# A change to a kernel

A Trainium2 kernel in raw Bass. Each change is traced through the code before it is run; then its result is given, and at the end why.

## The inputs

From the reference program:

~~~python
D_MODEL = 1024
BATCH = 1
SEQ = 1024
DEPTH = 1
GRID_W = 64
CTX_LEN = 256
A_HEADS = 4
A_DQK = 128
A_DV = 256
A_QK_WIDTH = A_HEADS * A_DQK
A_WIDTH = A_HEADS * A_DV
MLSTM_CHUNK = 128
SHORT_CONV_W = 5
B_GROUPS = 4
B_WIDTH = 1024
B_CHUNK = 128
ROWS_PER_CHUNK = B_CHUNK // GRID_W
D_FF = -(-(8 * D_MODEL) // (3 * 256)) * 256
N_MOD = 6
EPS = 1e-6
IN_SIZES = (A_QK_WIDTH, A_QK_WIDTH, A_WIDTH, A_WIDTH, 4 * A_HEADS, B_WIDTH, B_WIDTH, D_MODEL, D_MODEL)
IN_WIDTH = sum(IN_SIZES)
IN_SPLITS = tuple(int(s) for s in np.cumsum(IN_SIZES)[:-1])
kernel_name = 'hybrid_mlstm_gmlp_diffusion_block'
_drawn_inputs = setup_inputs
def setup_inputs(seed: int = 0) -> dict:
    key = jax.random.key(seed)
    ks = jax.random.split(key, 24)
    L, D = DEPTH, D_MODEL
    def nrm(k, shape, scale):
        return jax.random.normal(k, shape, jnp.float32) * scale
    gate_i = nrm(ks[11], (L, 2, A_HEADS), 0.1)
    gate_f = jnp.linspace(3.0, 6.0, A_HEADS, dtype=jnp.float32) + nrm(ks[12], (L, 2, A_HEADS), 0.1)
    gate_b = jnp.stack([gate_i, gate_f], axis=2).reshape(L, 4 * A_HEADS)
    return {
        'x': nrm(ks[0], (BATCH, SEQ, D), 1.0),
        'c': nrm(ks[1], (BATCH, D), 1.0),
        'ctx': nrm(ks[2], (BATCH, CTX_LEN, D), 1.0),
        'c_ctx': nrm(ks[3], (D,), 1.0),
        'w_ada': nrm(ks[4], (L, D, N_MOD * D), 0.5 * D ** -0.5),
        'b_ada': nrm(ks[5], (L, N_MOD * D), 0.02),
        'norm1_g': 1.0 + nrm(ks[6], (L, D), 0.1),
        'norm2_g': 1.0 + nrm(ks[7], (L, D), 0.1),
        'w_in': nrm(ks[8], (L, D, IN_WIDTH), D ** -0.5),
        'conv_w': nrm(ks[9], (L, SHORT_CONV_W, 2 * A_QK_WIDTH), SHORT_CONV_W ** -0.5),
        'conv_b': nrm(ks[10], (L, 2 * A_QK_WIDTH), 0.02),
        'gate_b': gate_b,
        'head_g': 1.0 + nrm(ks[13], (L, A_HEADS, A_DV), 0.1),
        'vnorm_g': 1.0 + nrm(ks[14], (L, B_WIDTH), 0.1),
        'w_spatial': nrm(ks[15], (L, B_GROUPS, B_CHUNK, B_CHUNK), 0.5 * B_CHUNK ** -0.5),
        'b_spatial': 1.0 + nrm(ks[16], (L, B_GROUPS, B_CHUNK), 0.1),
        'w_pa': nrm(ks[17], (L, A_WIDTH, D), A_WIDTH ** -0.5),
        'w_pb': nrm(ks[18], (L, B_WIDTH, D), B_WIDTH ** -0.5),
        'w_out': nrm(ks[19], (L, D, D), D ** -0.5),
        'w_ff1': nrm(ks[20], (L, D, D_FF), D ** -0.5),
        'w_ff3': nrm(ks[21], (L, D, D_FF), D ** -0.5),
        'w_ff2': nrm(ks[22], (L, D_FF, D), D_FF ** -0.5),
        'final_g': 1.0 + nrm(ks[23], (D,), 0.1),
    }
def setup_inputs(seed=0):
    import zlib
    import numpy as np
    out = dict(_drawn_inputs(seed))
    spreads = {}
    factors = {'ctx': 6.6,
     'c_ctx': 3.809,
     'b_ada': 2.676,
     'norm1_g': 3.007,
     'conv_b': 64.0,
     'head_g': 5.695,
     'vnorm_g': 8.0,
     'b_spatial': 4.552,
     'norm2_g': 4.788}
    for name, (base, spread) in spreads.items():
        noise = np.random.default_rng([zlib.crc32(name.encode()), seed]).standard_normal(out[name].shape)
        drawn = base * np.exp(spread * noise) if base else spread * noise
        out[name] = __import__('jax').numpy.asarray(drawn.astype(out[name].dtype))
    for name, factor in factors.items():
        out[name] = (out[name] * factor).astype(out[name].dtype)
    return out
~~~

## The kernel

This version passes the check below. Parts that the changes do not touch are left out, as marked.

~~~python
from contextlib import ExitStack
import concourse.bass as bass
from concourse import mybir
F32 = mybir.dt.float32
F32R = mybir.dt.float32r
I32 = mybir.dt.int32
ALU = mybir.AluOpType
ACT = mybir.ActivationFunctionType
AX = mybir.AxisListType.X
ds = bass.ds
P = 128
D = 1024
KT = D // P
NLAT, NCTX = 1024, 256
LT, CT = NLAT // P, NCTX // P
TT = LT + CT
HALF = 512
HEADS, DQK, DV = 4, 128, 256
L = 128
DFF = 2816
CW = 256
# ... lines 22 to 27 left out
CQ, CK, CV, CO, CG, CU, CVB, CGA, CGB = 0, 512, 1024, 2048, 3072, 3088, 4112, 5136, 6160
NEG = -1.0e30
DVA = DV + 2
QSCALE = 0.25 * DQK ** -0.5
N_H, N_V, N_U, N_O = 0, 12, 16, 18
# ... lines 33 to 40 stand in the diff
OPENS = (True, True, True, False, False, False, True)
CLOSES = (False, True, False, False, True, True, True)
# ... lines 43 to 62 left out
KH = KT // 2
GATES, GB = 8, 16
RAW_F = 16 * GB + 32
FILL = (GATES - 1, GATES + 3)
# ... lines 67 to 86 left out
    def enter(self, i, per, before=0):
# ... lines 88 to 91 left out
def build(nc, x, c, ctx, c_ctx, w_ada, b_ada, norm1_g, norm2_g, w_in, conv_w, conv_b, gate_b, head_g,
# ... lines 93 to 96 left out
    ada_v, win_v = rows_first(w_ada), rows_first(w_in)
    pa_v, pb_v, wo_v = rows_first(w_pa), rows_first(w_pb), rows_first(w_out)
    f1_v, f3_v, f2_v = rows_first(w_ff1), rows_first(w_ff3), rows_first(w_ff2)
    ya_dram = nc.dram_tensor("ya_dram", [P, KT, NLAT], F32, kind="Internal").ap()
    yb_dram = nc.dram_tensor("yb_dram", [P, KT, NLAT], F32, kind="Internal").ap()
    g_dram = nc.dram_tensor("g_dram", [P, 2 * KT, NLAT], F32, kind="Internal").ap()
# ... lines 103 to 108 stand in the diff
    w_dram = nc.dram_tensor("w_dram", [P, DU, PRODUCTS, 2, HALF], F32, kind="Internal").ap()
    es = ExitStack()
    with es:
        def sb(name, shape, dt=F32, stack=es):
            return stack.enter_context(nc.sbuf_tensor(name, shape, dt))
# ... lines 114 to 132 left out
        with ExitStack() as sM:
            with ExitStack() as tmp:
                ada_raw = [[sb(f"ada_raw{h}_{k}", [P, 2, HALF], stack=tmp) for k in range(KH)] for h in range(2)]
            R_hi = sb("R_hi", [P, KT, NLAT], F32R, sM)
# ... lines 137 to 139 left out
            R_lo = sb("R_lo", [P, KT, NLAT], F32R, sM)
# ... lines 141 to 150 left out
            whi2 = sb("whi2", [P, 2, 8 * CW], F32R, sM)
# ... lines 152 to 154 left out
            wlo2 = sb("wlo2", [P, 2, 8 * CW], F32R, sM)
            with ExitStack() as sH:
                ctx_hi = sb("ctx_hi", [P, KT, NCTX], F32R, sH)
                ctx_lo = sb("ctx_lo", [P, KT, NCTX], F32R, sH)
                with ExitStack() as s0:
                    xtok = sb("xtok", [P, TT, D], stack=s0)
# ... lines 161 to 164 left out
                with ExitStack() as s1:
                    mask = sb("mask", [P, 2, L], stack=s1)
                    G5 = sb("G5", [P, 5, 8, TT], stack=s1)
                    nMB = sb("nMB", [P, 2, NLAT], stack=s1)
                    hc = sb("hc", [P, 5, 2, TT], stack=s1)
                    cwh = sb("cwh", [P, 2, 6], stack=s1)
                    hgh = sb("hgh", [P, 2], stack=s1)
# ... lines 172 to 179 stand in the diff
                    with ExitStack() as tmp:
                        gate_out32 = sb("gate_out32", [P, GN], stack=tmp)
                    Cst = sb("Cst", [P, 2, 2, DVA], stack=s1)
# ... lines 183 to 198 left out
            with ExitStack() as sU:
                with ExitStack() as s3:
                    V = sb("V", [P, LT, D], stack=s3)
# ... lines 202 to 240 left out
        with ExitStack() as sF:
# ... lines 242 to 291 left out
                T_hi.append(sb(f"T_hi{n}", [P, KH, HALF], F32R, sF))
                T_lo.append(sb(f"T_lo{n}", [P, KH, HALF], F32R, sF))
# ... lines 294 to 299 stand in the diff
        def xs_at(t):
            return xs[:, (t + LT // 2) % LT, :]
# ... lines 302 to 310 left out
        M_FILL = (((0, 1), 0, 0), ((2, 3), 0, 0), ((4,), 0, 1), ((5,), 0, 1), ((6,), 0, 1), ((4,), 1, 4), ((5,), 1, 4),
# ... lines 312 to 342 left out
            return h32[:, k % 3 * TT * P:(k % 3 + 1) * TT * P]
        def h_ctx(k):
# ... lines 345 to 350 stand in the diff
        def update_bank(j, d):
            bank = d if j == 1 else 2 + d
            return PM[:, bank * HALF:bank * HALF + DVA - 1]
# ... lines 354 to 358 left out
        consts = sem("consts")
# ... lines 360 to 363 left out
        ada_late = [sem(f"ada_late{n}") for n in range(2)]
        rows_zero = sem("rows_zero")
        raw_in = [sem(f"raw_in{k}") for k in range(2)]
        hi_done = sem("hi_done")
        w_ready = [sem(f"w_ready{k}") for k in range(2)]
        tile_done = sem("tile_done")
        slot_free = [sem(f"slot_free{s}") for s in range(2)]
# ... lines 371 to 382 left out
        adarow_ready = sem("adarow_ready")
        adacol_done = sem("adacol_done")
        h_ready = sem("h_ready")
        h_act = sem("h_act")
        h_hi = sem("h_hi")
        h_lo = sem("h_lo")
# ... lines 389 to 397 left out
        gcol_done = sem("gcol_done")
# ... lines 399 to 417 left out
        h_written = sem("h_written")
# ... lines 419 to 492 left out
        out_done = sem("out_done")
        eps_at, eps_half_at = rs[:, 3, 14:15], rs[:, 3, 15:16]
# ... lines 495 to 500 stand in the diff
        def _(sp):
            def load_modulation(half, k, landed):
# ... lines 503 to 510 left out
            def load(n, *sources):
                for half in range(2):
                    for view, col, width in sources:
                        sp.lower_ap_dma(view[:, 4 * half:4 * half + 4, ds(col, width)])
                    sp.wait_ge(w_ready[half], n + 1)
                    at = 0
                    for view, col, width in sources:
                        dst = raw[half][:, :].rearrange("p (k n) -> p k n", k=4)[:, :, at:at + width]
                        sp.dma_start(dst, view[:, 4 * half:4 * half + 4, ds(col, width)])\
                            .then_inc(raw_in[half], 16)
                        at += width
            def load_half(half, *sources):
                sp.wait_ge(w_ready[half], 1)
                at = 0
                for view, col, width in sources:
                    dst = raw[half][:, :].rearrange("p (k n) -> p k n", k=4)[:, :, at:at + width]
# ... lines 527 to 557 left out
            def load_rows(n, block_no):
                for half in range(2):
                    sp.lower_ap_dma(f2_v[:, ds(block_no * 2 + half, 1), :])
                    sp.wait_ge(w_ready[half], n + 1)
# ... lines 562 to 572 stand in the diff
                sp.dma_start(ya_dram[:, ds(h * 2, 2), :], sgo[:, :, :]).then_inc(spill, 16)
            sp.wait_ge(vecT, 1)
            sp.wait_ge(rows_ready, 1)
            load_half(0, (win_v, CQ, DQK), (win_v, CK, DQK))
# ... lines 577 to 589 stand in the diff
            spill_ya(HEADS - 1)
            load(N_V + 3, (win_v, CVB + 3 * CW, CW))
# ... lines 592 to 603 left out
            sp.wait_ge(spill, 16 * HEADS + 1)
# ... lines 605 to 727 left out
        def _(pool):
# ... lines 729 to 755 left out
            pool.wait_ge(h_lo, 2 * KT)
# ... lines 757 to 760 left out
            nc.gpsimd.memset(zer[:, :], 0.0).then_inc(consts, 1)
            nc.gpsimd.memset(ones[:, :], 1.0).then_inc(consts, 1)
            nc.gpsimd.memset(mpv[:, :], 0.0).then_inc(consts, 1)
            pool.wait_ge(gates_mm, len(GATE_MOVES))
            own.link(nc.gpsimd.memset(mask[:, :, :], 0.0))
            for d, sign in ((0, 1), (1, -1)):
                nc.gpsimd.affine_select(out=mask[:, d, :], in_=mask[:, d, :], compare_op=ALU.is_ge, fill=NEG,
                                        base=0, pattern=[[sign, L]], channel_multiplier=-sign)\
                    .then_inc(consts, 1)
            for pad in (slice(0, PAD), slice(PAD + NLAT, 2 * PAD + NLAT)):
# ... lines 771 to 777 stand in the diff
                pool.dma_start(m_dram[:, at].rearrange("o (h n) -> (o h) n", h=HEADS), rows).then_inc(gate_in, 16)
# ... lines 779 to 783 left out
            def weigh(h):
# ... lines 785 to 791 left out
                for d in range(2):
# ... lines 793 to 798 stand in the diff
                pool.wait_ge(nm_ready, h * 2 + 2)
                load_maxima(h + 1)
            weigh(HEADS - 1)
            pool.wait_ge(spill, 16 * HEADS + 1)
# ... lines 803 to 811 left out
            pool.wait_ge(tile_done, T_U)
# ... lines 813 to 930 left out
        def _(act):
            own = Chain(act, act_own)
            def split_hi(raw_at, buf, free=None, scaled=None, halves=(0, 1)):
                if free is not None:
                    act.wait_ge(tile_done, free)
                for half in halves:
                    if scaled is None:
                        act.wait_ge(raw_in[half], raw_at)
                    else:
                        act.wait_ge(w2_scaled, scaled + half)
                    nc.scalar.activation(whi[buf][:, half * 4 * CW:(half + 1) * 4 * CW], raw[half][:, :],
                                         ACT.Copy).then_inc(hi_done, 1)
# ... lines 943 to 973 left out
            for k in range(KT):
                if k == 3:
                    split_hi(32, A, halves=(1,))
                if k == KH:
                    act.wait_ge(ada_mm, KT)
                    nc.scalar.activation(mod_row_buf[1], mod_row_bank, ACT.Copy).then_inc(adarow_ready, 1)
# ... lines 980 to 982 left out
                if k % 2 == 1:
                    if k >= 3:
                        act.wait_ge(h_lo, 2 * (k - 3) + 1)
# ... lines 986 to 988 left out
                nc.scalar.activation(ctx_hi[:, k, :], xnT[:, k, 0:NCTX], ACT.Identity, scale=a1[:, 1, k:k + 1],
# ... lines 990 to 996 stand in the diff
            def kc_out(T):
# ... lines 998 to 1009 stand in the diff
                act.wait_ge(conv_done, h * 3 + (which + 1))
                nc.scalar.activation(dst, src, ACT.Tanh, scale=0.5).then_inc(th_done, 1)
            def weights_b(h):
                act.wait_ge(small_in, h * 32 + 32)
                act.wait_ge(qk_ready, h * 2 + 2)
                for d in range(2):
                    for t in range(LT):
                        at = slice(t * L, (t + 1) * L)
                        i = nc.scalar.activation(WB[:, d, at], nMB[:, d, at], ACT.Exp,
                                                 bias=hc[:, 3, d, CT + t:CT + t + 1])
                i.then_inc(wb_ready, 1)
            def weights_d(h):
                act.wait_ge(nm_ready, h * 2 + 2)
                for d in range(2):
                    for t in range(LT):
                        at = PAD + t * L
                        i = nc.scalar.activation(work[:, d, at:at + L], work[:, d, at:at + L], ACT.Exp,
                                                 bias=hc[:, 0, d, CT + t:CT + t + 1])
# ... lines 1028 to 1037 stand in the diff
                for n, t in enumerate((4, 3, 5, 2, 6, 1, 7, 0)):
                    act.wait_ge(h_written, h * 16 + (10 + n // 2 * 2))
# ... lines 1040 to 1045 left out
            nc.scalar.activation(frow[0:4, :], PM[64:68, GC:GC + TT * P], ACT.Copy).then_inc(f_copied, 1)
            nc.scalar.activation(frow[32:36, 0:NCTX], PM[96:100, GC + NCTX - 1:GC - 1:-1], ACT.Copy)\
# ... lines 1048 to 1102 stand in the diff
            for i in range(2):
                for t in range(LT):
                    if i == 0 and t == 2:
                        act.wait_ge(spill, 16 * HEADS + 1)
                    if t in (2, 5):
                        split_next(2 * i + t // 3 + (N_V + 2), 2 * (1 - i) + t // 3, T_V + LT if i else None)
                    act.wait_ge(tile_done, i * LT + (T_V + t + 1))
                    nc.scalar.activation(V[:, t, i * HALF:(i + 1) * HALF], held[0][t % 4], ACT.Gelu_apprx_tanh)\
                        .then_inc(slot_free[t % 4 // 2], 1)
                    if i == 1:
                        act.wait_ge(slot_free[t % 4 // 2], T_V // 2 + LT // 2 + t // 4 * 2 + t % 2 + 2)
# ... lines 1114 to 1116 left out
            for q in range(0, 4, 2):
                nc.scalar.activation(Tr_hi[:, q:q + 2, :], Tacc[:, q:q + 2, :], ACT.Copy).then_inc(sums_hi_d, 1)
            act.wait_ge(wspT_done, 1)
            nc.scalar.activation(wspT[:, :, :], PM[:, HALF:2 * HALF].rearrange("p (g t) -> p g t", g=4),
                                 ACT.Copy).then_inc(sums_hi_d, 1)
# ... lines 1122 to 1392 left out
        def _(dve):
# ... lines 1394 to 1406 left out
            def split_lo(n, buf, halves=(0, 1)):
                for half in halves:
                    at = slice(half * 4 * CW, (half + 1) * 4 * CW)
                    dve.wait_ge(hi_done, n * 2 + (half + 1))
                    v.tensor_tensor(wlo[buf][:, at], raw[half][:, :], whi[buf][:, at].bitcast(F32),
                                    ALU.subtract).then_inc(w_ready[half], 1)
            def split_lo_piece(n, buf, piece):
                half, at = piece // 4, slice(piece * CW, (piece + 1) * CW)
                dve.wait_ge(hi_done, n * 2 + (half + 1))
                i = v.tensor_tensor(wlo[buf][:, at], raw[half][:, piece % 4 * CW:(piece % 4 + 1) * CW],
                                    whi[buf][:, at].bitcast(F32), ALU.subtract)
                if piece % 4 == 3:
                    i.then_inc(w_ready[half], 1)
            def split_lo_half(n, buf, half):
                at = slice(half * 4 * CW, (half + 1) * 4 * CW)
                dve.wait_ge(hi_done, n * 2 + (half + 1))
                v.tensor_tensor(wlo[buf][:, at], raw[half][:, :], whi[buf][:, at].bitcast(F32), ALU.subtract)\
                    .then_inc(w_ready[half], 1)
# ... lines 1425 to 1484 left out
            for k in range(KT):
# ... lines 1486 to 1488 left out
                if k >= 3:
                    dve.wait_ge(h_lo, 2 * k - 4)
# ... lines 1491 to 1501 left out
                v.tensor_tensor(R_lo[:, k, :], h_lat(k), R_hi[:, k, :].bitcast(F32), ALU.subtract).then_inc(h_lo, 1)
                dve.wait_ge(h_ready, k + k // 2 + 2 if k % 2 == 0 else k + k // 2 + 2)
                dve.wait_ge(h_hi, 2 * k + 2)
                v.tensor_tensor(ctx_lo[:, k, :], h_ctx(k), ctx_hi[:, k, :].bitcast(F32), ALU.subtract)\
# ... lines 1506 to 1512 stand in the diff
                v.tensor_copy(cwh[:, 0, :].unsqueeze(2), taps[:, :, ds(h, 1)])
                own.link(v.tensor_copy(cwh[:, 1, :].unsqueeze(2), taps[:, :, ds(h + HEADS, 1)]))
            def conv(dst, src, which, width):
                own.link(v.tensor_scalar(dst, src[:, 0:width], cwh[:, which, 1:2], cwh[:, which, 0:1],
                                         ALU.mult, ALU.add))
                for m in range(1, TAPS):
                    i = v.scalar_tensor_tensor(out=dst, in0=src[:, m:m + width],
                                               scalar=cwh[:, which, m + 1:m + 2], in1=dst,
                                               op0=ALU.mult, op1=ALU.add)
                    if m < TAPS - 1:
# ... lines 1523 to 1529 stand in the diff
            dve.wait_ge(gate_in, 16 * 5)
            v.tensor_scalar(urow[0:4, :], PM[0:4, GC:GC + TT * P], gb[0:4, 0:1], None, ALU.add)
            v.tensor_scalar(urow[32:36, 0:NCTX], PM[32:36, GC + NCTX - 1:GC - 1:-1], gb[32:36, 0:1], None, ALU.add)
            own.link(v.tensor_scalar(urow[32:36, NCTX:], PM[32:36, GC + TT * P - 1:GC + NCTX - 1:-1],
                                     gb[32:36, 0:1], None, ALU.add))
            dve.wait_ge(f_copied, 3)
# ... lines 1536 to 1544 stand in the diff
            dve.wait_ge(consts, 7)
            for j in range(TT):
                at = slice(j * L, (j + 1) * L)
# ... lines 1548 to 1574 left out
            def tile_gates():
                dve.wait_ge(gcol_done, 1)
# ... lines 1577 to 1589 left out
                dve.wait_ge(consts, 14)
            def columns_of(h):
                v.tensor_copy(hc[:, :, :, :],
# ... lines 1593 to 1601 stand in the diff
                own.link(v.scalar_tensor_tensor(out=qT[:, :], in0=WB[:, 0, :], scalar=1.0, in1=qT[:, :],
# ... lines 1603 to 1609 left out
            def attend(h):
# ... lines 1611 to 1626 left out
                for j in range(TT):
                    for d in range(2):
                        if j == TT - 1:
                            continue
                        bank = update_bank(j, d)
                        dve.wait_ge(dc_done, h * 18 + (2 * j + d + 1))
                        if j == 0:
                            v.tensor_copy(Cst[:, d, 1, 0:DVA - 1], bank).then_inc(c_ready, 1)
                        else:
                            dve.wait_ge(c_ready, h * 18 + (2 * j + d - 1))
                            t = tile_of(d, j)
                            v.scalar_tensor_tensor(out=Cst[:, d, (j + 1) % 2, 0:DVA - 1],
                                                   in0=Cst[:, d, j % 2, 0:DVA - 1], scalar=hc[:, 4, d, t:t + 1],
                                                   in1=bank, op0=ALU.mult, op1=ALU.add).then_inc(c_ready, 1)
# ... lines 1641 to 1647 stand in the diff
                    dve.wait_ge(num_done, h * 16 + (2 * (j - CT) + 2))
# ... lines 1649 to 1652 left out
                    for d, t in ((0, t0), (1, t1)):
                        bank = PM[:, d * HALF:d * HALF + DV] if j % 2 else PD[d][:, 0:DV]
                        if j - CT < LT // 2:
                            v.tensor_scalar(Hh[:, t - CT, :], bank, den[:, 2, d:d + 1], None, ALU.mult)\
                                .then_inc(h_written, 1)
                        else:
# ... lines 1659 to 1682 stand in the diff
                columns_of(h)
                taps_of(h)
                dve.wait_ge(head_cols, h + 1)
# ... lines 1686 to 1692 stand in the diff
            for q in range(4):
# ... lines 1694 to 1705 left out
            dve.wait_ge(act_own, TT - 1 + HEADS * LT + LT)
# ... lines 1707 to 2084 left out
        def _(pe):
            mm = nc.tensor.matmul
            def ready(n, half):
                pe.wait_ge(w_ready[half], n + 2)
# ... lines 2089 to 2092 left out
            def channels(s, n, buf, m, hi, lo, dst=None, done=tile_done, ks=range(KT)):
                w = [q[buf][:, :].rearrange("p (k n) -> p k n", k=KT)[:, :, m * P:(m + 1) * P]
                     for q in (whi, wlo)]
                width = NCTX if hi is ctx_hi else HALF
                dst = PD[s] if dst is None else dst
                for k in ks:
                    if k % 4 == 0:
                        ready(n, k // 4)
                    for step, (wk, src) in enumerate(((w[0], hi), (w[0], lo), (w[1], hi))):
                        for e, part in enumerate(halves(src, k)):
                            i = mm(dst[:, e * HALF:e * HALF + width], wk[:, k, :], part,
                                   start=(k == 0 and step == 0), stop=(k == KT - 1 and step == 2))
                if ks[-1] == KT - 1:
                    i.then_inc(done, 1)
            def tokens(s, n, buf, hi, lo, tiles, wait=None):
                w = [q[buf][:, :].rearrange("p (k n) -> p k n", k=KT) for q in (whi, wlo)]
                for e, t in enumerate(tiles):
                    at = slice(t * P, (t + 1) * P)
                    for k in range(KT):
                        if k % 4 == 0:
                            ready(n, k // 4)
                        if wait is not None:
                            wait(k)
                        for step, (src, wk) in enumerate(((hi, w[0]), (hi, w[1]), (lo, w[0]))):
                            i = mm(PD[s][:, e * HALF:e * HALF + CW], src[:, k, at], wk[:, k, :],
                                   start=(k == 0 and step == 0), stop=(k == KT - 1 and step == 2))
                i.then_inc(tile_done, 1)
# ... lines 2120 to 2211 left out
            def gate_columns():
                pe.wait_ge(row_ready, 1)
                for t in range(TT):
                    mm(PM[:, 16 * t:16 * t + 16], gstk[:, t * P:(t + 1) * P], gsel[:, :], start=True, stop=True)
                mm(PM[:, 160:320], ones[:, :], dg[:, :, :, :].rearrange("p k r j -> p (k r j)"),
                   start=True, stop=True).then_inc(gcol_done, 1)
            def v_tile(i, t):
                pe.wait_ge(slot_free[t % 4 // 2], T_V // 2 + max(4 * i + t // 4 * 2 + t % 2, 1))
                w = [q[:, :, :].rearrange("p b (k n) -> p k b n", k=KT) for q in ((whi2, wlo2), (wo_hi2, wo_lo2))[i]]
                dst = held[0][t % 4].rearrange("p (b n) -> p b n", b=2)
                for k in range(KT):
# ... lines 2223 to 2225 left out
                    for step, (src, wk) in enumerate(((R_hi, w[0]), (R_hi, w[1]), (R_lo, w[0]))):
                        last = mm(dst, src[:, k, t * P:(t + 1) * P], wk[:, k, :, :],
                                  start=(k == 0 and step == 0), stop=(k == KT - 1 and step == 2))
                last.then_inc(tile_done, 1)
            def v_part(t, b, ks=range(KT)):
                if b == 0 and ks[0] == 0:
                    pe.wait_ge(slot_free[t // 2], T_V // 2 + 1)
                w = [q[:, b, :].rearrange("p (k n) -> p k n", k=KT) for q in (whi2, wlo2)]
                for k in ks:
                    if k % 4 == 0:
                        ready(N_V + b, k // 4)
                    for step, (src, wk) in enumerate(((R_hi, w[0]), (R_hi, w[1]), (R_lo, w[0]))):
                        last = mm(held[0][t][:, b * CW:(b + 1) * CW], src[:, k, t * P:(t + 1) * P], wk[:, k, :],
# ... lines 2239 to 2284 stand in the diff
                            continue
                        t = tile_of(d, j)
# ... lines 2287 to 2293 left out
                           start=True, stop=True).then_inc(dc_done, 1)
                    if j < CT:
# ... lines 2296 to 2302 stand in the diff
                    def past(d, bank, lat):
                        pe.wait_ge(c_ready, h * 18 + (2 * j + d - 1))
# ... lines 2305 to 2315 left out
                    else:
                        for d in range(2):
# ... lines 2318 to 2327 stand in the diff
                        for t in range(2):
                            v_part(t, 0, ks)
# ... lines 2330 to 2332 left out
                for m in range(2):
                    for t in range(LT):
# ... lines 2335 to 2340 stand in the diff
            head(HEADS - 1, last=True)
            def free(T):
                pe.wait_ge(slot_free[T % 2], T // 2 + 1)
# ... lines 2344 to 2349 left out
            pe.wait_ge(pm_free, 2 * HEADS + 2)
            pe.wait_ge(small_in, 32 * HEADS + 32)
# ... lines 2352 to 2354 left out
            def mod_sums():
                pe.wait_ge(sums_ready, 2)
                for q in range(4):
                    for n, part in enumerate((Tr_hi, Tr_lo)):
                        for e in range(2):
                            last = mm(PM[0:4, (2 + e) * HALF:(3 + e) * HALF], pick_r[:, q, :],
# ... lines 2361 to 2579 left out
~~~

## The check

Each version is built for the chip and then run in the instruction-level simulator with its race detector on. The run must end, and the outputs must be finite and agree with the reference within bounds. A version can fail by a data race, a semaphore race, a deadlock, NaN or inf, wrong values, a read of memory that it has not written, or a refusal by the build. The simulator fills memory that was never written with NaN and refuses most reads of bytes that still belong to an earlier tile. The race detector takes semaphore waits and drains, with what follows from them, as order. Queue order serves between TensorE's matmuls and transposes, except in the row-tile case below; on another engine it does not order a compute instruction's write after an earlier compute instruction's read, whatever the distance. It also counts as data races, when nothing orders them, two engines on one PSUM bank and 32-partition quadrant, reads included; two matmuls from different row tiles of one tiling mode into one bank and quadrant; and two Pool instructions in which different Q7 cores both read or both write the same 16 partitions, the cores being counted from each operand's start partition. A wait on an engine's compute instruction covers its earlier compute instructions. Most reads of SBUF or PSUM bytes last written under another tensor's name are refused, padding included.

## Change 1, to the kernel above

~~~diff
--- before.py
+++ after.py
@@ -33,8 +33,10 @@
 T_H, T_V, T_U, T_P1 = 0, 40, 56, 64
 GN = (NLAT + NCTX) // 4
 GATE_MOVES = (((0, 0, 256), (1, 0, 320), (3, 0, 320)), ((0, 256, 320), (2, 128, 320)), ((2, 0, 128),))
-HT = 10
-A, B = 0, 1
+HT = 5
+VT = 2 * (LT + CT)
+A, B, VA, VB = 0, 1, 4, 5
+V_BANK = (2, 3, 0, 1) * 4 + (2, 3, 2, 3)
 LINKS_H = 50
 MAGIC = float(0x5F3759DF)
 BANK_OF = (0, 2, 1, 0, 1, 0, 3)
@@ -103,6 +105,7 @@
     xs_dram = nc.dram_tensor("xs_dram", [P, LT, D], F32, kind="Internal").ap()
     mod_dram = nc.dram_tensor("mod_dram", [4, D], F32, kind="Internal").ap()
     yT_dram = nc.dram_tensor("yT_dram", [P, 2, 4, KH, HALF], F32, kind="Internal").ap()
+    v_dram = nc.dram_tensor("v_dram", [P, HEADS, TT * DVA], F32, kind="Internal").ap()
     m_dram = nc.dram_tensor("m_dram", [1, 2 * HEADS * NLAT], F32, kind="Internal").ap()
     f_dram = nc.dram_tensor("f_dram", [P, NBLK, NLAT], F32, kind="Internal").ap()
     fs_dram = nc.dram_tensor("fs_dram", [P, DU, 4, 2, HALF], F32, kind="Internal").ap()
@@ -172,8 +175,11 @@
                     den = sb("den", [P, 4, 2], stack=s1)
                     work = sb("work", [P, 2, NLAT + 2 * PAD], stack=s1)
                     kcraw = sb("kcraw", [P, NCTX + 2 * PAD], stack=s1)
+                    kT = sb("kT", [P, TT * P], stack=s1)
+                    with ExitStack() as tmp:
+                        vw_hi = sb("vw_hi", [P, 2, 8 * CW], F32R, tmp)
+                        vw_lo = sb("vw_lo", [P, 2, 8 * CW], F32R, tmp)
                     qT = sb("qT", [P, NLAT], stack=s1)
-                    kT = sb("kT", [P, TT * P], stack=s1)
                     WB = sb("WB", [P, 2, NLAT], stack=s1)
                     ktok = sb("ktok", [P, TT, DQK], stack=s1)
                     vaug = sb("vaug", [P, TT, DVA], stack=s1)
@@ -294,6 +300,10 @@
             g2B = sb("g2B", [P, D], stack=sF)
         whi = [q[:, b, :] for q in (whi2, wo_hi2) for b in range(2)]
         wlo = [q[:, b, :] for q in (wlo2, wo_lo2) for b in range(2)]
+        whi += [vw_hi[:, b, :] for b in range(2)]
+        wlo += [vw_lo[:, b, :] for b in range(2)]
+        v_stage = [nMB[:, :, :].rearrange("p d n -> p (d n)")[:, s * 2 * DVA:(s + 1) * 2 * DVA]
+                   .rearrange("p (h n) -> p h n", h=2) for s in range(3)]
         PDs = es.enter_context(nc.psum_tensor("PD", [P, 4 * HALF], F32))
         PD = [PDs[:, s * 2 * HALF:(s + 1) * 2 * HALF] for s in range(2)]
         PM = es.enter_context(nc.psum_tensor("PM", [P, 4 * HALF], F32))
@@ -345,6 +355,7 @@
             return h_all(k)[:, 0:NCTX]
         def h_lat(k):
             return h_all(k)[:, NCTX:]
+        V_FREED = [(3, 2)[b // 2] + sum(q // 2 == b // 2 for q in V_BANK[0:n + 1]) for n, b in enumerate(V_BANK)]
         held = [[PD[0][:, 0:HALF], PD[0][:, HALF:], PD[1][:, 0:HALF], PD[1][:, HALF:]],
                 [PM[:, n * HALF:(n + 1) * HALF] for n in range(4)]]
         wide = [PD[0][:, :], PD[1][:, :], PM[:, 0:2 * HALF], PM[:, 2 * HALF:]]
@@ -495,6 +506,7 @@
         last_at = [rs[:, 1, 12 + i:13 + i] for i in range(4)]
         last_half_at = [rs[:, 2, 12 + i:13 + i] for i in range(4)]
         root_d = cth_ready
+        v_stored, v_in, of_late = ada_late[0], ada_late[1], 16 * KH
         sums_in, sums_out, place_in = x_in[LT], x_in[LT + 1], ada_in[0:PRODUCTS]
         block = es.enter_context(nc.Block())
         @block.sync
@@ -562,11 +574,14 @@
                     dst = raw[half][:, :].rearrange("p (o n) -> p o n", o=1)
                     sp.dma_start(dst, f2_v[:, ds(block_no * 2 + half, 1), :]).then_inc(raw_in[half], 16)
             def load_qk(h):
-                load(h * 3, (win_v, h * DQK + CQ, DQK), (win_v, h * DQK + CK, DQK))
-            def load_v(h):
-                load(h * 3 + 1, (win_v, h * DV + CV, CW))
+                load(h * 2 + 4, (win_v, h * DQK + CQ, DQK), (win_v, h * DQK + CK, DQK))
+            def load_v(b):
+                load(b + 1, (win_v, b * CW + CV, CW))
             def load_o(h):
-                load(h * 3 + 2, (win_v, h * DV + CO, CW))
+                load(h * 2 + 5, (win_v, h * DV + CO, CW))
+            def load_values(h):
+                sp.lower_ap_dma(v_dram[:, ds(h, 1), :])
+                sp.dma_start(vaug[:, :, :].rearrange("p t n -> p (t n)").unsqueeze(1), v_dram[:, ds(h, 1), :])                    .then_inc(v_in, 16)
             def spill_ya(h):
                 sp.lower_ap_dma(ya_dram[:, ds(h * 2, 2), :])
                 sp.wait_ge(pm_free, h * 2 + 4)
@@ -577,13 +592,18 @@
             for k in range(KT):
                 load_modulation(1, k, ada_late[k // KH])
             load_half(1, (win_v, CQ, DQK), (win_v, CK, DQK))
-            load_v(0)
+            for b in range(4):
+                load_v(b)
+            load_o(0)
+            sp.wait_ge(tile_done, 3 + TT)
+            sp.wait_ge(v_stored, of_late + 16 * VT)
+            load_values(0)
             with sp.Fori(0, HEADS - 1) as h:
-                load_o(h)
                 load_qk(h + 1)
-                load_v(h + 1)
+                load_o(h + 1)
+                sp.wait_ge(h_written, h * 16 + 16)
+                load_values(h + 1)
                 spill_ya(h)
-            load_o(HEADS - 1)
             load(N_V, (win_v, CVB, DQK), (win_v, CVB + DQK, DQK))
             load(N_V + 1, (win_v, CVB + CW, CW))
             load(N_V + 2, (win_v, CVB + 2 * CW, CW))
@@ -771,7 +791,9 @@
                 nc.gpsimd.memset(work[:, :, pad], 0.0).then_inc(consts, 1)
             for pad in (slice(0, PAD), slice(PAD + NCTX, 2 * PAD + NCTX)):
                 nc.gpsimd.memset(kcraw[:, pad], 0.0).then_inc(consts, 1)
-            nc.gpsimd.memset(vaug[:, :, DV:DVA], 1.0).then_inc(consts, 1)
+            for s in range(3):
+                i = nc.gpsimd.memset(v_stage[s][:, :, DV:DVA], 1.0)
+            i.then_inc(consts, 1)
             pool.wait_ge(rows_made, 1)
             for d, rows in ((0, nM[0:4, :]), (1, nMr[32:36, :])):
                 at = slice(d * HEADS * NLAT, (d + 1) * HEADS * NLAT)
@@ -793,6 +815,7 @@
                     nc.gpsimd.tensor_tensor(WB[:, d, :], WB[:, d, :], qT[:, :], ALU.mult)\
                         .then_inc(qw_ready, 1)
             pool.wait_ge(gate_in, 16 * 7)
+            pool.wait_ge(v_stored, of_late + 16 * VT)
             load_maxima(0)
             with pool.Fori(0, HEADS - 1) as h:
                 weigh(h)
@@ -990,7 +1013,7 @@
                                      bias=b1[:, 1, k:k + 1]).then_inc(h_hi, 1)
             act.wait_ge(gate_k, KT)
             nc.scalar.activation(gate_out32[:, :], PM[:, HALF:HALF + GN], ACT.Copy).then_inc(gate_copied, 1)
-            split_hi(48, B)
+            split_hi(48, VA)
             def q_out(T, m):
                 act.wait_ge(tile_done, T + 1 + m)
                 nc.scalar.activation(work[:, m, PAD:PAD + NLAT], PD[m][:, :], ACT.Copy).then_inc(slot_free[m], 1)
@@ -998,12 +1021,17 @@
                 act.wait_ge(tile_done, T + 3)
                 nc.scalar.activation(kcraw[:, PAD:PAD + NCTX], PD[0][:, 0:NCTX], ACT.Copy)\
                     .then_inc(slot_free[0], 1)
-            def v_out(T, n):
-                s = (3 + n) % 2
-                act.wait_ge(tile_done, T + (4 + n))
-                nc.scalar.activation(vaug[:, 2 * n:2 * n + 2, 0:DV],
-                                     PD[s][:, :].rearrange("p (t n) -> p t n", t=2)[:, :, 0:DV],
-                                     ACT.Copy).then_inc(slot_free[s], 1)
+            def v_out(n):
+                pair, t, bank = n // TT, n % TT, V_BANK[n]
+                act.wait_ge(tile_done, 3 + n + 1)
+                if n == 0:
+                    act.wait_ge(consts, 14)
+                if n >= 3:
+                    act.wait_ge(v_stored, of_late + 16 * (n - 2))
+                nc.scalar.activation(v_stage[n % 3][:, :, 0:DV], held[0][bank].rearrange("p (h n) -> p h n", h=2),
+                                     ACT.Copy).then_inc(slot_free[bank // 2], 1)
+                act.wait_ge(slot_free[bank // 2], V_FREED[n])
+                act.dma_start(v_dram[:, 2 * pair:2 * pair + 2, t * DVA:(t + 1) * DVA], v_stage[n % 3][:, :, :]).then_inc(v_stored, 16)
             def tanh_of(h, which):
                 dst, src = ((WB[:, 0, :], qT[:, :]), (WB[:, 1, :], kT[:, NCTX:]),
                             (junkH[:, :], kT[:, 0:NCTX]))[which]
@@ -1028,10 +1056,10 @@
                 i.then_inc(d_ready, 1)
             def o_out(h, T, m):
                 act.wait_ge(spill, h * 16 + 1)
-                act.wait_ge(tile_done, T + (9 + m))
+                act.wait_ge(tile_done, T + (4 + m))
                 nc.scalar.activation(sgo[:, m, :], PD[m][:, :], ACT.Tanh, scale=0.5).then_inc(slot_free[m], 1)
             def o_gain(h, m):
-                act.wait_ge(slot_free[m], h * 5 + 6)
+                act.wait_ge(slot_free[m], (h * 3 + 12, h * 2 + 15)[m])
                 nc.scalar.activation(sgo[:, m, :], sgo[:, m, :], ACT.Identity, scale=hgh[:, m:m + 1],
                                      bias=hgh[:, m:m + 1]).then_inc(sgo_ready, 1)
             def squares(h):
@@ -1048,55 +1076,57 @@
                 .then_inc(f_copied, 1)
             nc.scalar.activation(frow[32:36, NCTX:], PM[96:100, GC + TT * P - 1:GC + NCTX - 1:-1], ACT.Copy)\
                 .then_inc(f_copied, 1)
+            split_hi(64, VB)
             act.wait_ge(sig_arg, 1)
             own.link(nc.scalar.activation(lrow[:, :], lrow[:, :], ACT.Exp, scale=-1.0))
             nc.scalar.activation(lrow[:, :], lrow[:, :], ACT.Ln, bias=1.0).then_inc(sig_ln, 1)
             act.wait_ge(consts, 14)
-            kc_out(T_H)
-            v_out(T_H, 0)
-            split_hi(64, A, T_H + 3)
-            tanh_of(0, 0)
-            for n in range(1, 5):
-                v_out(T_H, n)
+            kc_out(0)
+            for n in range(4):
+                v_out(n)
+            split_hi(80, A, 3)
+            for n in range(4, 6):
+                v_out(n)
+            split_hi(96, B)
             act.wait_ge(exp_arg, 1)
             nc.scalar.activation(G5[:, 1, :, :], G5[:, 1, :, :], ACT.Exp).then_inc(g5_ready, 1)
             nc.scalar.activation(G5[:, 2, :, :], G5[:, 2, :, :], ACT.Exp, scale=-1.0).then_inc(g5_ready, 1)
             nc.scalar.activation(G5[:, 4, :, :], G5[:, 4, :, :], ACT.Exp).then_inc(g5_ready, 1)
+            for n in range(6, 11):
+                v_out(n)
+            tanh_of(0, 0)
+            v_out(11)
             tanh_of(0, 1)
             tanh_of(0, 2)
-            o_out(0, T_H, 0)
-            o_gain(0, 0)
-            weights_b(0)
-            weights_d(0)
-            o_out(0, T_H, 1)
-            split_hi(96, A)
-            o_gain(0, 1)
+            for n in range(12, VT - 2):
+                v_out(n)
+            act.wait_ge(gcol_done, 2)
+            split_hi(112, B)
+            for n in range(VT - 2, VT):
+                v_out(n)
+            def head_end(h, T):
+                split_hi(h * 48 + 144, A, T + 3)
+                weights_b(h)
+                o_out(h, T, 0)
+                weights_d(h)
+                o_gain(h, 0)
+                o_out(h, T, 1)
+                split_hi(h * 48 + 160, B)
+                o_gain(h, 1)
+            head_end(0, VT)
             squares(0)
-            split_hi(112, B)
             with act.Fori(1, HEADS) as h:
-                T = h * HT + T_H
+                T = h * HT + VT
                 q_out(T, 0)
                 q_out(T, 1)
                 kc_out(T)
                 tanh_of(h, 0)
-                v_out(T, 0)
                 tanh_of(h, 1)
                 tanh_of(h, 2)
-                split_hi(h * 64 + 64, A, T + 3)
-                for n in range(1, 4):
-                    v_out(T, n)
-                weights_b(h)
-                v_out(T, 4)
-                weights_d(h)
-                o_out(h, T, 0)
-                o_gain(h, 0)
-                o_out(h, T, 1)
-                split_hi(h * 64 + 96, A)
-                o_gain(h, 1)
+                head_end(h, T)
                 own.enter(h, LT, 1)
                 squares(h)
                 own.leave(HEADS)
-                split_hi(h * 64 + 112, B)
             act.wait_ge(pm_free, 10)
             nc.scalar.activation(junkH[:, 0:1], one1[:, :], ACT.Gelu_apprx_tanh)
             act.wait_ge(pm_free, 10)
@@ -1506,7 +1536,7 @@
                     .then_inc(h_lo, 1)
                 if k == 3:
                     split_lo(N_H, A, (1,))
-            split_lo(N_H + 1, B)
+            split_lo(1, VA)
             def taps_of(h):
                 v.tensor_scalar(hgh[:, :], cols2[:, ds(h * 2, 2)], 0.5, None, ALU.mult)
                 taps = cols[:, 80:128].rearrange("p (m t) -> p m t", t=8)
@@ -1523,7 +1553,7 @@
                         own.link(i)
                 i.then_inc(conv_done, 1)
             def conv_q(h):
-                dve.wait_ge(slot_free[0], h * 5 + 2)
+                dve.wait_ge(slot_free[0], 2 if isinstance(h, int) else h * 3 + 10)
                 conv(qT[:, :], work[:, 0, :], 0, NLAT)
             dve.wait_ge(gates_mm, len(GATE_MOVES))
             dve.wait_ge(rows_zero, 2)
@@ -1536,9 +1566,7 @@
             own.link(v.tensor_scalar(frow[:, :], frow[:, :], gb[:, 1:2], None, ALU.add))
             v.scalar_tensor_tensor(out=lrow[:, :], in0=frow[:, :], scalar=-1.0, in1=frow[:, :],
                                    op0=ALU.mult, op1=ALU.max).then_inc(sig_arg, 1)
-            dve.wait_ge(consts, 14)
-            taps_of(0)
-            conv_q(0)
+            split_lo(2, VB)
             dve.wait_ge(sig_ln, 1)
             own.link(v.scalar_tensor_tensor(out=frow[:, :], in0=frow[:, :], scalar=0.0, in1=lrow[:, :],
                                             op0=ALU.min, op1=ALU.subtract))
@@ -1593,9 +1621,9 @@
                               G5[:, :, :, :].rearrange("p g (d h) t -> p g d (h t)", d=2)[:, :, :, ds(h * TT, TT)])\
                     .then_inc(head_cols, 1)
             def conv_k(h):
-                dve.wait_ge(slot_free[1], h * 5 + 2)
+                dve.wait_ge(slot_free[1], 2 if isinstance(h, int) else h * 2 + 14)
                 conv(kT[:, NCTX:], work[:, 1, :], 1, NLAT)
-                dve.wait_ge(slot_free[0], h * 5 + 3)
+                dve.wait_ge(slot_free[0], 3 if isinstance(h, int) else h * 3 + 11)
                 conv(kT[:, 0:NCTX], kcraw[:, :], 1, NCTX)
             def silu_qk(h):
                 dve.wait_ge(th_done, h * 3 + 1)
@@ -1641,7 +1669,7 @@
                     if j < CT:
                         continue
                     if j < CT + 4:
-                        split_lo_piece(h * 3 + (N_H + 3), A, j - CT)
+                        split_lo_piece(h * 2 + 7, B, j - CT)
                     t0, t1 = tile_of(0, j), tile_of(1, j)
                     floor = hc[:, 2, :, :].rearrange("p d t -> p (d t)")[:, t0:TT + t1 + 1:TT + t1 - t0]
                     bden = PM[:, DV:DV + HALF + 1:HALF] if j % 2 else PDs[:, DV:DV + 2 * HALF + 1:2 * HALF]
@@ -1659,24 +1687,29 @@
                             v.scalar_tensor_tensor(out=Hh[:, t - CT, :], in0=bank, scalar=den[:, 2, d:d + 1],
                                                    in1=Hh[:, t - CT, :], op0=ALU.mult, op1=ALU.add)\
                                 .then_inc(h_written, 1)
-                split_lo_half(h * 3 + (N_H + 3), A, 1)
+                split_lo_half(h * 2 + 7, B, 1)
                 dve.wait_ge(act_own, h * LT + (TT - 1 + LT))
                 rsqrt(LT, DV)
                 for t in range(LT):
                     i = v.tensor_scalar(Hh[:, t, :], Hh[:, t, :], rs[:, 2, t:t + 1], None, ALU.mult)
                 i.then_inc(hn_ready, 1)
-                split_lo(h * 3 + (N_H + 4), B)
                 dve.wait_ge(yt_done, h + 1)
                 for m in range(2):
                     dve.wait_ge(sgo_ready, h * 2 + (m + 1))
                     v.tensor_tensor(sgo[:, m, :], PM[:, m * NLAT:(m + 1) * NLAT], sgo[:, m, :], ALU.mult)\
                         .then_inc(pm_free, 1)
-            split_lo(2, A)
+            split_lo(3, A)
+            split_lo(4, B)
             tile_gates()
             columns_of(0)
+            taps_of(0)
+            dve.wait_ge(tile_done, 3 + TT)
+            conv_q(0)
             conv_k(0)
             dve.wait_ge(head_cols, 1)
             silu_qk(0)
+            split_lo(5, B)
+            split_lo(6, A)
             attend(0)
             with dve.Fori(1, HEADS) as h:
                 own.enter(h, LINKS_H, 1)
@@ -1686,7 +1719,7 @@
                 conv_q(h)
                 conv_k(h)
                 silu_qk(h)
-                split_lo(h * 3 + 2, A)
+                split_lo(h * 2 + 6, A)
                 attend(h)
                 own.leave(HEADS)
             split_lo(N_V + 2, 2)
@@ -2239,46 +2272,62 @@
                                   start=(k == 0 and step == 0), stop=(k == KT - 1 and step == 2))
                 if b == 1:
                     last.then_inc(tile_done, 1)
+            def v_product(n, bs, done):
+                pair, t, bank = n // TT, n % TT, V_BANK[n]
+                w = [q[:, :, :].rearrange("p b (k n) -> p k b n", k=KT) for q in ((vw_hi, vw_lo), (whi2, wlo2))[pair]]
+                dst = held[0][bank].rearrange("p (b n) -> p b n", b=2)[:, bs, :]
+                src_hi, src_lo = (ctx_hi, ctx_lo) if t < CT else (R_hi, R_lo)
+                at = slice(t * P, (t + 1) * P) if t < CT else slice((t - CT) * P, (t - CT + 1) * P)
+                pe.wait_ge(slot_free[bank // 2], max(V_FREED[n] - 2, (3, 2)[bank // 2]))
+                for k in range(KT):
+                    if k % 4 == 0:
+                        for b in range(bs.start, bs.stop):
+                            ready(1 + 2 * pair + b, k // 4)
+                    for step, (src, wk) in enumerate(((src_hi, w[0]), (src_hi, w[1]), (src_lo, w[0]))):
+                        last = mm(dst, src[:, k, at], wk[:, k, bs, :],
+                                  start=(k == 0 and step == 0), stop=(k == KT - 1 and step == 2))
+                if done is not None:
+                    last.then_inc(done, 1)
+            def values_first():
+                pe.wait_ge(slot_free[0], 2)
+                channels(0, 0, A, 1, ctx_hi, ctx_lo)
+                both, left, right = slice(0, 2), slice(0, 1), slice(1, 2)
+                for n in range(4):
+                    v_product(n, left, None)
+                for n in range(4):
+                    v_product(n, right, tile_done)
+                for n in range(4, VT - 2):
+                    if n == 6:
+                        gate_columns()
+                    v_product(n, both, tile_done)
+                v_product(VT - 2, right, None)
+                v_product(VT - 1, right, gcol_done)
+                v_product(VT - 2, left, tile_done)
+                v_product(VT - 1, left, tile_done)
             def head(h, first=False, last=False):
-                def free(c):
-                    pe.wait_ge(slot_free[c % 2], h * 5 + (c // 2 + 1))
-                n = h * 3 + N_H
-                free(2)
-                channels(0, n, A, 1, ctx_hi, ctx_lo)
-                free(3)
-                tokens(1, n + 1, B, ctx_hi, ctx_lo, (0, 1))
-                for p in range(4):
-                    free(4 + p)
-                    tokens(p % 2, n + 1, B, R_hi, R_lo, (2 * p, 2 * p + 1))
-                if first:
-                    gate_columns()
-                    free(8)
-                    channels(0, n + 2, A, 0, R_hi, R_lo)
-                    free(9)
-                    channels(1, n + 2, A, 1, R_hi, R_lo, ks=range(0, KH))
+                n = h * 2 + 5
+                if not first:
+                    pe.wait_ge(slot_free[0], h * 3 + 10)
+                    channels(0, h * 2 + 4, A, 1, ctx_hi, ctx_lo)
+                pe.wait_ge(slot_free[0], h * 3 + 11)
+                channels(0, n, B, 0, R_hi, R_lo)
                 pe.wait_ge(qk_ready, h * 2 + 2)
                 pe.wait_ge(pm_free, h * 2 + 2)
                 for t in range(TT):
                     at = t * P if t < CT else NLAT + (t - CT) * P
                     i = nc.tensor.transpose(PM[:, at:at + P], kT[:, t * P:(t + 1) * P], ident[:, :])
                 i.then_inc(ktr_done, 1)
-                if first:
-                    channels(1, n + 2, A, 1, R_hi, R_lo, ks=range(KH, KT))
-                else:
-                    free(8)
-                    channels(0, n + 2, A, 0, R_hi, R_lo)
+                pe.wait_ge(slot_free[1], h * 2 + 14)
+                channels(1, n, B, 1, R_hi, R_lo, ks=range(0, KH))
                 pe.wait_ge(ktok_ready, h * 2 + 1)
                 for t in range(LT):
                     i = mm(PM[:, t * L:(t + 1) * L], kT[:, NCTX + t * L:NCTX + (t + 1) * L],
                            qT[:, t * L:(t + 1) * L], start=True, stop=True)
                 i.then_inc(s_done, 1)
-                if not first:
-                    free(9)
-                    channels(1, n + 2, A, 1, R_hi, R_lo)
+                channels(1, n, B, 1, R_hi, R_lo, ks=range(KH, KT))
                 pe.wait_ge(ktok_ready, h * 2 + 2)
                 pe.wait_ge(kw_ready, h * 2 + 2)
-                for s in range(2):
-                    pe.wait_ge(slot_free[s], h * 5 + 5)
+                pe.wait_ge(v_in, h * 16 + (of_late + 16))
                 for j in range(TT):
                     for d in range(2):
                         if j == TT - 1:
@@ -2296,7 +2345,7 @@
                         continue
                     def own_chunk(d, bank, lat, t):
                         if j == CT:
-                            pe.wait_ge(slot_free[d], h * 5 + 6)
+                            pe.wait_ge(slot_free[d], (h * 3 + 12, h * 2 + 15)[d])
                         if j > CT + 1:
                             pe.wait_ge(h_written, h * 16 + (2 * (j - CT) + d - 3))
                         mm(bank, work[:, d, PAD + lat:PAD + lat + L], vaug[:, t, 0:DVA - 1], start=True, stop=False)
@@ -2318,10 +2367,8 @@
                             own_chunk(d, banks[d], lats[d], tiles[d])
                             past(d, banks[d], lats[d])
                 if not last:
-                    for m in range(2):
-                        pe.wait_ge(h_written, h * 16 + (13 + m))
-                        free(10 + m)
-                        channels(m, n + 3, A, m, R_hi, R_lo)
+                    pe.wait_ge(h_written, h * 16 + 13)
+                    channels(0, h * 2 + 6, A, 0, R_hi, R_lo)
                 else:
                     pe.wait_ge(h_written, h * 16 + 14)
                     for ks in (range(KH), range(KH, KT)):
@@ -2335,6 +2382,10 @@
                         at = m * NLAT + t * P
                         i = nc.tensor.transpose(PM[:, at:at + P], Hh[:, t, m * P:(m + 1) * P], ident[:, :])
                 i.then_inc(yt_done, 1)
+                if not last:
+                    pe.wait_ge(h_written, h * 16 + 14)
+                    channels(1, h * 2 + 6, A, 1, R_hi, R_lo)
+            values_first()
             head(0, first=True)
             with pe.Fori(1, HEADS - 1) as h:
                 head(h)
~~~

### Trace

1. Hunks in order.
- Constants: `HT` 10→5, `VT = 2 * (LT + CT)` = 20, buffers `VA, VB` = 4, 5, and the 20-entry `V_BANK`.
- DRAM: `v_dram` [P, 4, 2580].
- SBUF: `kT` moves up; `vw_hi`/`vw_lo` (16 KiB each) are temporaries over `qT`, `WB`, `ktok`, `vaug` and what follows. `v_stage` is three 516-float slots inside `nMB`.
- `V_FREED` holds per-tile `slot_free` counts. `v_stored`, `v_in` reuse `ada_late[0]`, `ada_late[1]` from base `of_late` = 64.
- SP: weight loads renumbered, all V weights loaded first, `load_values` brings `vaug` back.
- Pool: ones go into `v_stage`; a wait on `v_stored` comes before `load_maxima(0)`.
- ACT: `v_out(n)` copies PSUM to a stage slot and issues a DMA; splits and o waits renumbered.
- DVE: splits, convolution and tap order changed.
- PE: `v_product`, `values_first`, and a shorter `head`.

2. Weight numbers. SP loads n=0 (qk0), 1..4 (V), 5 (o0), then qk(h)=2h+4 and o(h)=2h+5, so o(3)=11 and `N_V`=12 follows. The `raw_in` totals are 32, 48, 64, 80, 96, 112, then 144 (qk1), 160 (o1), stepping by 48. `split_hi(h * 48 + 144)` and `+ 160` match; at h=3 they give 288 and 304, which are `N_V` and `N_V + 1`. DVE splits 1, 2, 3, 4, 5, 6, then 7 in `attend(0)`, 8 at h=1, and 12, 13 at h=3. The order agrees with `hi_done`.

3. `tile_done`. The start is one q tile, one latent k tile and one context k tile, 3. Then 20 V tiles give 23, and o(0) gives 25. Each later head adds q once, k twice and o twice, so the end is 25 + 15 = 40 = `T_V`. For h=1, T = 25 and `q_out(T, 0)` waits 26, the q tile of head 1. The count closes.

4. `slot_free`. Before V, slot 0 reaches 3 and slot 1 reaches 2. `V_BANK` puts 8 tiles in banks 0/1 and 12 in banks 2/3, giving 11 and 14. The o copies give 12 and 15, as `(h * 3 + 12, h * 2 + 15)[m]` says. At the end, 9+12 = 21 and 6+15 = 21 equal `T_V // 2 + 1`. For n=4 (bank 2), `V_FREED` is 5 and PE waits 3, reached by the copy of n=0 in the same bank. For n=19 (bank 3) it waits 12 on slot 1, which covers the copy of n=17. Closed.

5. Does the left/right split of a bank spoil sums? For n=0..3 the left columns finish before the right group starts. The Trainium skill's PSUM page states that `first_mm` clears bits over the bank, not data. The left group is complete, so its data stay. For n=18, 19 the right side is complete before the left starts. Closed.

6. Deadlock around `gcol_done`. ACT does `v_out` up to 17, then waits `gcol_done` 2. PE's right halves of 18 and 19 need the copies of 16 and 17, both earlier on ACT. They also need weight 4 in B, split before. ACT then refills B with `split_hi(112, B)`, while PE's left halves read A. `split_hi(144, A, T + 3)` waits 23, all V tiles. DVE's `tile_gates` needs `gate_columns` at n=6, which needs copies through n=3 at most, issued before `exp_arg`. `conv_q(0)` waits `tile_done` 13, so n=9; that needs the copy of n=5, also before `exp_arg`. No cycle appears in the printed lines.

7. Overlay of `vw_*`. They span 32768 bytes; `qT` 4096 + `WB` 8192 + `ktok` 5120 + `vaug` 10320 = 27728. The first writer of `qT` is `conv_q(0)` after `tile_done` 13, when pair 0 (n=0..9) is complete. `tanh_of(0, 0)` into `WB` follows `conv_done`, and SP's `load_values(0)` waits `3 + TT` = 13. The other 5040 bytes fall under tensors in lines left out; their order cannot be read. `kT`'s move lets `vw` avoid it.

8. Staged ones. Each slot's columns `DV:DVA` are memset by Pool on `v_stage`, with `consts` incremented by the last memset. `v_out(0)` waits 14. Later copies write only `0:DV`, so the ones persist. 1548 of `nMB`'s 2048 floats are used. Pool's `load_maxima(0)` overwrites `nMB` only after `v_stored` reaches 64 + 320, the sum of all 20 stores. Closed for that full-count wait.

9. Reload of `vaug`. `load_values(h + 1)` waits `h_written` at `h * 16 + 16`, after the last numerators of the head. PE waits `v_in` at `h * 16 + 80`, with one such DMA in flight. Both APs are [P, 1, 2580]. Closed.

10. Reuse of stage slots. Is slot `n % 3` free when `v_out(n)` writes it? The lines are:
`if n >= 3: act.wait_ge(v_stored, of_late + 16 * (n - 2))`, then the ACTIVATE into `v_stage[n % 3]`, then `act.dma_start(v_dram[...], v_stage[n % 3][:, :, :]).then_inc(v_stored, 16)`.
At n=3 the wait is 64 + 16 = 80, meant as "store 0 has finished". Stores 0, 1 and 2 have all been issued by then, each adding 16 to the one semaphore, and nothing between them waits for an earlier store. At n=10 the wait is 64 + 128: stores 0..7 are intended, while 8 and 9 may also be in flight. At n=19 it is 64 + 272, with 17 and 18 in flight beyond those intended.

11. Does the issuing queue repair this? All three stores are issued from ACT. The Trainium skill's DMA page says completion is not FIFO per issuing engine, that each store's increment arrives as engine completions, and that a threshold of 16·(k+1) on a shared semaphore can be met by a later DMA's increments. It asks for one semaphore per in-flight slot. Here store 1 or 2 can supply increments for the wait at n=3. That is a wait that different increments can meet. The same gap leaves the ACTIVATE into slot 0 unordered against store 0's read of it.

12. Could another wait in between order it? `act.wait_ge(slot_free[bank // 2], V_FREED[n])` covers the ACTIVATE before its DMA, not the store's end. `tile_done` concerns PE only. The first wait that needs every store is 64 + 320, by SP and Pool, too late. The visible multi-DMA waits of the passing code (`small_in` at `h * 32 + 32`, `gate_in` at `16 * 7`) appear to take whole totals; this one takes a partial one.

13. Weighing. Counts, PSUM reuse, `vaug` reload and deadlock order close. The partial-count wait on `v_stored` is met first at n=3 and recurs to n=19, independent of data. Its consequence is also a data race on `v_stage`, but the fault lies in the ambiguous wait itself, so a semaphore race is the likeliest report. The remaining doubt is whether the detector takes stores from one queue as finishing in order.

Verdict before the run: it fails with a semaphore race (chance of passing: 17 in 100).

### Result

The version failed with a data race.

~~~text
RaceCondition: Single-core race (core 0)
WRITE(vw_hi) without proper synchronization with prior op READ(xtok) which is DVE instruction #91, but this WRITE is only synchronized with DVE instructions through #90.
Prior Instruction I-3568 : DVE TensorTensor wait:S[h_hi]>=15 out=[dt.float32r@R_lo_set+7168:[[8192, 128], [1, 1024]]] in=[dt.float32@xtok_set+5632:[[10240, 128], [1, 1024]], dt.float32@R_hi_set+7168:[[8192, 128], [1, 1024]]] op=AluOpType.subtract  update:S[h_lo]++1
Current Instruction I-1603 : ACT Activation wait:S[raw_in0]>=48 out=[dt.float32r@vw_hi_set:[[4096, 128], [1, 1024]]] in=[dt.float32@raw0_set:[[1024, 128], [1, 1024]], 0, 1, 0] func=ActivationFunctionType.Copy  update:S[hi_done]++1
~~~

## Trying a fix

ACT's I-1603 is the first half of `split_hi(48, VA)`: it waits for `raw_in0` at 48 and writes `vw_hi`. DVE #91, I-3568, is the k=7 subtraction into `R_lo` (offset 7168 is 7·1024), and it reads `h_lat(7)` in `xtok`. The two tensors share bytes because `vw_hi` is a temporary in `s1`, after `s0` closed. ACT's order reaches only DVE #90. The old target B lay in `whi2`, outside that reuse. Step 7 looked only at later tenants. The k=7 lines raise `h_lo` to 15, then 16, and both read `xtok`, so a repair needs `h_lo` at `2 * KT` ahead of that split. Placed on ACT, it also orders DVE's `vw_lo` writes through `hi_done`. Separately, the partial waits on `v_stored` of steps 10 and 11 remain; waiting for all earlier stores before issuing the next makes every count whole.

~~~diff
--- before.py
+++ after.py
@@ -1014,4 +1014,5 @@
             act.wait_ge(gate_k, KT)
             nc.scalar.activation(gate_out32[:, :], PM[:, HALF:HALF + GN], ACT.Copy).then_inc(gate_copied, 1)
+            act.wait_ge(h_lo, 2 * KT)
             split_hi(48, VA)
             def q_out(T, m):
@@ -1027,9 +1028,9 @@
                 if n == 0:
                     act.wait_ge(consts, 14)
-                if n >= 3:
-                    act.wait_ge(v_stored, of_late + 16 * (n - 2))
                 nc.scalar.activation(v_stage[n % 3][:, :, 0:DV], held[0][bank].rearrange("p (h n) -> p h n", h=2),
                                      ACT.Copy).then_inc(slot_free[bank // 2], 1)
                 act.wait_ge(slot_free[bank // 2], V_FREED[n])
+                if n >= 1:
+                    act.wait_ge(v_stored, of_late + 16 * n)
                 act.dma_start(v_dram[:, 2 * pair:2 * pair + 2, t * DVA:(t + 1) * DVA], v_stage[n % 3][:, :, :]).then_inc(v_stored, 16)
             def tanh_of(h, which):
~~~

`h_lo` reaches 16 before DVE enters `split_lo(1, VA)`, so the added wait cannot close a cycle there. Store n is issued only after stores 0 to n-1 are complete; the wait at n-1 already covers store n-3, so slot `n % 3` is free. No count changes and no semaphore is added. The remaining risk is an overlay of `vw_hi` or `vw_lo` with a tensor in left-out lines, or a DMA that still reads `xtok`. Chance of passing: 60 in 100.

The patched version passed the check.

The run confirms both hunks together; neither was tested alone, nor was the patched version run on a chip. The `h_lo` wait cures the race. "a repair needs `h_lo` at `2 * KT`" is too strong: 15 covers the clashing read, since `h_ctx(7)` ends at 5632, below the start of `vw_hi`. The stores lose their overlap with one another; a semaphore per stage slot would keep it.

## Why change 1 failed

The deciding rule is the checker's: a write needs a wait that covers the earlier read on another engine. Before the change the split wrote `whi2`, allocated in `sM` and live beside `xtok`. The Trainium skill's overview calls unsynchronized access to one memory a real hazard, so the outputs on a chip could be wrong too. The `v_stored` rule stands in step 11; no run reported that fault.

The trace in hindsight. Step 7 went wrong by omission. It compared `vw_*` only with other tensors of `s1` and never asked which older tensor had held those bytes. The printed scopes show `s0` with `xtok` closing before `s1` opens. The printed `s1` tensors ahead of `vw_hi` sum to 6410 floats plus 6·`PAD` and any padding, so `vw_hi` starts inside `xtok`'s 10240 floats. Pool's printed `pool.wait_ge(h_lo, 2 * KT)`, ahead of its memset of `mask` in `s1`, was the clue: ACT's printed waits before `split_hi(48, VA)` do not name that total. Where `h_lat` lies is in lines left out; the message supplies it. Step 7 was also wrong that the other 5040 bytes fall under tensors in lines left out. `gate_out32` and `Cst` are printed directly after `vaug`, and `Cst` takes 4128 bytes, so only the last 912 or so, padding aside, lie under tensors not printed.

Steps 10 and 11 found a second fault, the shared `v_stored` with partial totals. It stands by the DMA page and is a chip hazard; no run shows how the checker would report it alone. In the patched version each wait on `v_stored` counts all the stores issued before it, and the next store is issued after that wait. Step 13 was right that the version fails but wrong in the kind: it named a semaphore race from this second fault, and the run stopped at the data race that step 7 had missed.

To carry over. When a buffer's writes move into a later-opened scope, find which tensor of the closed scope held those bytes and check that each new write is ordered after the last access to those bytes; another engine's full-count wait before its first writes there is a clue.
